# A change to a kernel

A Trainium2 kernel in raw Bass. Each change is traced through the code before it is run; then its result is given, and at the end why.

## The inputs

From the reference program:

~~~python
D_MODEL = 1024
BATCH = 1
SEQ = 256
DEPTH = 1
MEM_LEN = 256
EPS = 1e-6
S5_WIDTH = 512
S5_GROUP = 16
S5_GROUPS = S5_WIDTH // S5_GROUP
S5_STATE = 64
SGU_WIDTH = 1024
SGU_HEADS = 8
SGU_HEAD_DIM = SGU_WIDTH // SGU_HEADS
CHUNK = 128
XATTN_HEADS = 4
XATTN_HEAD_DIM = D_MODEL // XATTN_HEADS
D_FF = ((8 * D_MODEL // 3 + 255) // 256) * 256
OFF_U = S5_WIDTH
OFF_V = OFF_U + SGU_WIDTH
OFF_GA = OFF_V + SGU_WIDTH
OFF_GB = OFF_GA + D_MODEL
IN_COLS = OFF_GB + D_MODEL
DEPTH_2 = 2
GRID_W = 64
CTX_LEN = 256
HEAD_DIM = 64
BRANCH_WIDTH = D_MODEL // 2
FOURIER_GROUP_DIM = 64
FOURIER_GROUPS = BRANCH_WIDTH // FOURIER_GROUP_DIM
CONV_WIDTH = BRANCH_WIDTH
CONV_KERNEL = 31
GQA_Q_HEADS = BRANCH_WIDTH // HEAD_DIM
GQA_GROUP = 4
GQA_KV_HEADS = GQA_Q_HEADS // GQA_GROUP
DIFF_QK_DIM = HEAD_DIM
DIFF_V_DIM = 2 * HEAD_DIM
DIFF_HEADS = BRANCH_WIDTH // DIFF_V_DIM
N_BRANCH = 4
FFN_HIDDEN = -(-8 * D_MODEL // (3 * 256)) * 256
ROPE_BASE = 10000.0
Q_BLOCK = 128
LN_EPS = 1e-5
def setup_inputs(seed=0):
    out = dict(first_inputs(seed))
    for name, value in second_inputs(seed + 1).items():
        if name != "x":
            out[name + "_2"] = value
    return out
def setup_inputs(seed=0):
    import zlib
    import numpy as np
    out = dict(_drawn_inputs(seed))
    spreads = {}
    factors = {'mix_norm_g': 4.762,
     's5_lam_re': 8.0,
     's5_lam_im': 3.506,
     's5_log_step': 3.547,
     's5_b_re': 4.925,
     's5_b_im': 4.935,
     's5_c_re': 4.946,
     's5_c_im': 4.872,
     'sgu_ln_g': 8.0,
     'sgu_ln_b': 8.0,
     'sgu_bias': 7.574,
     'xattn_norm_g': 8.0,
     'mem_norm_g': 8.0,
     'ffn_norm_g': 3.892,
     'norm_mix_2': 8.0,
     'conv_b_2': 8.0,
     'conv_ln_g_2': 8.0,
     'conv_ln_b_2': 8.0,
     'q_norm_2': 8.0,
     'k_norm_2': 8.0,
     'lam_q1_2': 4.222,
     'lam_k1_2': 3.076,
     'lam_q2_2': 3.802,
     'lam_k2_2': 5.47,
     'diff_norm_2': 8.0,
     'norm_ffn_2': 6.851,
     'final_norm_2': 2.904}
    for name, (base, spread) in spreads.items():
        noise = np.random.default_rng([zlib.crc32(name.encode()), seed]).standard_normal(out[name].shape)
        drawn = base * np.exp(spread * noise) if base else spread * noise
        out[name] = __import__('jax').numpy.asarray(drawn.astype(out[name].dtype))
    for name, factor in factors.items():
        out[name] = (out[name] * factor).astype(out[name].dtype)
    return out
~~~

## The kernel

This version passes the check below. Parts that the changes do not touch are left out, as marked.

~~~python
from contextlib import ExitStack
import concourse.bass as bass
from concourse import mybir
import numpy as np
F32 = mybir.dt.float32
F32R = mybir.dt.float32r
ALU = mybir.AluOpType
ACT = mybir.ActivationFunctionType
AX = mybir.AxisListType
P = 128
T = 256
D = 1024
DC = D // P
# ... lines 14 to 16 left out
FC = F // P
# ... lines 18 to 21 left out
MEM_HEADS = 4
# ... lines 23 to 36 left out
    at = 0
# ... lines 38 to 58 left out
BANKS = {"proj0": ((0, 1), (2, 3)), "gate1": ((0,), (1,), (2,), (0,)), "proj1": ((1, 2), (0, 1)),
# ... lines 60 to 66 left out
    at, uses = 0, [0] * 4
# ... lines 68 to 83 left out
def early_order():
    fill = [("zu", 0), ("zu", 1)] + [(name, k) for name in ("mem_k", "mem_v", "zv") for k in range(4)] + [("zu", 2), ("zu", 3)]
# ... lines 86 to 91 left out
    return start, scan, fill[-1:]
# ... lines 93 to 95 left out
DENSE_AT = {x: i for i, x in enumerate([x for x in EARLY if x[0] != "ada"])}
# ... lines 97 to 106 left out
    def __init__(self, first, turn=0):
        self.first, self.turn = first, turn
# ... lines 109 to 114 left out
def build(nc, t, out, consts):
    ctx = ExitStack()
    with ctx:
        def sb(name, shape, dt=F32):
            return ctx.enter_context(nc.sbuf_tensor(name, shape, dt))
        def sem(name):
            return ctx.enter_context(nc.semaphore(name))
        raw = sb("raw", [P, RAW, UNIT])
        over = ExitStack()
        with over:
            s5h = over.enter_context(nc.sbuf_tensor("s5h", [P, 8192], F32))
        w_high = sb("w_high", [P, RAW, UNIT], F32R)
        over = ExitStack()
        with over:
            s5z = over.enter_context(nc.sbuf_tensor("s5z", [P, 4096], F32))
        w_rest = sb("w_rest", [P, REST, UNIT], F32R)
        ahead_of_n = sb("ahead_of_n", [P, 48])
        over = ExitStack()
        with over:
            n_mem = over.enter_context(nc.sbuf_tensor("n_mem", [P, DC, T], F32))
            n_x = over.enter_context(nc.sbuf_tensor("n_x", [P, DC, T], F32))
        n_high = sb("n_high", [P, DC, T], F32R)
        n_rest = sb("n_rest", [P, DC, T], F32R)
        behind_n = sb("behind_n", [P, 208])
        over = ExitStack()
        with over:
            hx = over.enter_context(nc.sbuf_tensor("hx", [P, DC, T], F32))
            hc = over.enter_context(nc.sbuf_tensor("hc", [P, DC, T], F32))
# ... lines 143 to 149 stand in the diff
        over = ExitStack()
        with over:
            ada_rows = over.enter_context(nc.sbuf_tensor("ada_rows", [P, LAYERS, P], F32))
        qd_r = sb("qd_r", [P, T], F32R)
        b_ada = sb("b_ada", [P, LAYERS, 48])
        swap = sb("swap", [P, P])
        dup = sb("dup", [P, 2, P])
        pair_ones = sb("pair_ones", [P, P])
        ones = sb("ones", [P, P])
        masks = sb("masks", [P, 4])
        cols = sb("cols", [P, NVEC])
        cols2 = sb("cols2", [P, 6])
        tapc = sb("tapc", [P, LAYERS, TAPS * HC])
        mod = sb("mod", [P, LAYERS, 96])
        modg = sb("modg", [P, LAYERS, 2, 2, DC])
        silu_c = sb("silu_c", [P, DC, 2])
        flat = sb("flat", [P, 2])
        lam = sb("lam", [P, LAYERS, 8])
        stats = sb("stats", [P, 2, 8])
        soft = sb("soft", [P, 4, 4])
        rstd = sb("rstd", [P, T])
        m = sb("m", [P, DC, T])
        gate = sb("gate", [P, DC, T])
        over = ExitStack()
        with over:
            hid_high = over.enter_context(nc.sbuf_tensor("hid_high", [P, FC, T], F32R))
            hid_rest = over.enter_context(nc.sbuf_tensor("hid_rest", [P, FC, T], F32R))
        over = ExitStack()
        with over:
            b_high = over.enter_context(nc.sbuf_tensor("b_high", [P, HC, T], F32R))
            again = ExitStack()
            with again:
                b_sq = again.enter_context(nc.sbuf_tensor("b_sq", [P, HC, T], F32))
            b_rest = over.enter_context(nc.sbuf_tensor("b_rest", [P, HC, T], F32R))
            again = ExitStack()
            with again:
                work = again.enter_context(nc.sbuf_tensor("work", [P, 9216], F32))
            work_r = over.enter_context(nc.sbuf_tensor("work_r", [P, 9216], F32R))
        over = ExitStack()
        with over:
            b_land = over.enter_context(nc.sbuf_tensor("b_land", [P, 2048], F32))
        over = ExitStack()
        with over:
            s5w = over.enter_context(nc.sbuf_tensor("s5w", [P, 11264], F32))
# ... lines 194 to 202 left out
        zu = work[:, 0:2048].rearrange("p (c t) -> p c t", c=DC)
        zv = work[:, 2048:4096].rearrange("p (a n) -> p a n", a=2)
        o_mem = work[:, 2048:4096].rearrange("p (c t) -> p c t", c=DC)
# ... lines 206 to 209 left out
        sgu_b = kv[:, 4096:5120].rearrange("p (h t) -> p h t", h=SGU_HEADS)
# ... lines 211 to 213 left out
        ln_gb = n_mem[:, :, :].rearrange("p a t -> p (a t)").rearrange("p (a n) -> p a n", a=2)
        par = n_mem[:, :, :].rearrange("p a t -> p (a t)")
        mem_kT = kv[:, 0:2048].rearrange("p (c t) -> p c t", c=DC)
        mem_v = kv[:, 2048:4096].rearrange("p (a n) -> p a n", a=2)
        kdup = kv[:, 0:1024].rearrange("p (h t) -> p h t", h=2)
# ... lines 219 to 229 stand in the diff
        def store_of(key):
            at = STORE[kind_of(key)]
            exps = [work[:, at["exp"] + i * at["step"]:at["exp"] + (i + 1) * at["step"]] for i in range(3)]
            n = 2 * at["step"]
            return exps, [work_r[:, at[x]:at[x] + n].rearrange("p (c q) -> p c q", q=T) for x in ("turned", "turned_rest")]
# ... lines 235 to 239 left out
        yb_high, yb_rest = hid_high[:, 0:DC, :], work_r[:, 2048:4096].rearrange("p (c t) -> p c t", c=DC)
# ... lines 241 to 247 left out
        s5c = kv[:, 5120:5280].rearrange("p (i n) -> p i n", i=5)
        doubled = kv[:, 4096:4608].rearrange("p (i k h n) -> p i k h n", i=2, k=4, h=2)
        squared = kv[:, 4608:4672].rearrange("p (i n) -> p i n", i=2)
# ... lines 251 to 258 left out
        L = ctx.enter_context(nc.psum_tensor("L", [P, 4, 512], F32))
        M = ctx.enter_context(nc.psum_tensor("M", [P, 4, 512], F32))
# ... lines 261 to 264 left out
        high_ready, rest_ready, unit_done = sem("high_ready"), sem("rest_ready"), sem("unit_done")
# ... lines 266 to 276 left out
        bank_free = [sem(f"bank_free{i}") for i in range(4)]
# ... lines 278 to 280 left out
        turned, turned_out = sem("turned"), sem("turned_out")
# ... lines 282 to 296 left out
        probs_T_rest, op_high, op_rest = sem("probs_T_rest"), sem("op_high"), sem("op_rest")
# ... lines 298 to 366 left out
        def after(name, b):
            return BANK_AFTER[name][b]
        def evacuated(eng, name):
            for b in range(4):
                eng.wait_ge(bank_free[b], after(name, b))
        def multiplied(eng, name):
            eng.wait_ge(unit_done, FIRST[name] + COUNT[name])
        FILL = {"mem": (), "diff": (("gate1", 0, 4), ("proj1", 0, 1)),
                "gqa": (("proj1", 1, 2), ("gate3", 0, 4), ("proj3", 0, 2), ("gate2", 0, 2))}
        AHEAD = {"mem": 0, "diff": 0, "gqa": 4}
        def fill_units(key):
            return [(key[:2] + name, k) for name, k0, k1 in FILL[kind_of(key)] for k in range(k0, k1)]
        def quarters_at(key, i):
            units, ahead, n = fill_units(key), AHEAD[kind_of(key)], len(TASKS[key])
            spread = 4 * len(units) - ahead
            at = range(ahead) if i < 0 else range(ahead + spread * i // n, ahead + spread * (i + 1) // n)
# ... lines 383 to 385 left out
        TASKS = {}
        def _tasks():
            g = group = head = 0
            for key, heads, maps in [("mem", MEM_HEADS, 1)] + [(p + k, h, n) for p in ("c0", "x0", "x1")
                                                              for k, h, n in (("diff", DIFF_HEADS, 2), ("gqa", 8, 1))]:
                tasks = []
                for h in range(heads):
                    for qt in range(2):
                        for mp in range(maps):
                            tasks.append(dict(g=g, group=group, head=head, h=h, qt=qt, map=mp,
                                              whole=mp == maps - 1, end=mp == maps - 1 and qt == 1))
# ... lines 397 to 407 left out
        def keys_of(key):
            return (0, T) if key == "mem" else (T, T) if key[0] == "c" else (0, 2 * T)
        def operand(key, what, h):
            k0, nk = keys_of(key)
            kc = slice(k0 // P, (k0 + nk) // P)
            if key == "mem":
                return {"k": mem_kT[:, 2 * h:2 * h + 2, :], "q": zu[:, 2 * h:2 * h + 2, :],
                        "v": mem_v[:, :, 2 * h * P:2 * (h + 1) * P]}[what]
            if kind_of(key) == "gqa":
                return {"k": kdup[:, h // 4, k0:k0 + nk], "q": qk[:, h // 2, :],
                        "v": vrow[:, kc, h // 4 * HEAD:(h // 4 + 1) * HEAD]}[what]
            return {"k": kdT[:, h, k0:k0 + nk], "q": dq[:, h, :], "v": vdrow[:, kc, h * P:(h + 1) * P]}[what]
        def shaped(buf, like):
            if len(like.shape) == 2:
                return buf[:, 0:like.shape[1]]
            return buf[:, 0:like.shape[1] * like.shape[2]].rearrange("p (a n) -> p a n", a=like.shape[1])
        Q_AT = {"mem": (0, 512), "gqa": (3200, 256), "diff": (4480, 256)}
        def split_of(key, what, h):
# ... lines 426 to 432 stand in the diff
                return shaped(buf[:, at + slot * w:at + (slot + 1) * w], like), shaped(work_r[:, q0 + n * qw:q0 + (n + 1) * qw], like)
            return [shaped(buf[:, at + (2 * slot + i) * w:at + (2 * slot + i + 1) * w], like) for i in range(2)]
        SPLITS, NEED = {}, {}
        def _splits():
            done = 0
            for key, tasks in TASKS.items():
                firsts = {x["h"]: i for i, x in reversed(list(enumerate(tasks)))}
# ... lines 440 to 455 stand in the diff
            l, g = grp // 3, grp % 3
            flat_rope = rope[:, :, :].rearrange("p a t -> p (a t)")
            for q in range(4):
                for s in range(2):
                    at = s * 48 + g * 16 + q * 4
# ... lines 461 to 464 left out
        def _(sp):
# ... lines 466 to 477 left out
            sp.dma_start(gate[:, :, :].rearrange("p a t -> p (a t)").rearrange("p (a n) -> p a n", a=2),
                         t["mem"][0].rearrange("(a p) n -> p a n", p=P)).then_inc(mem_in, 16)
            w_in = t["w_in"][0]
            early_from = {"xa": (w_in, 0), "zu": (w_in, HALF), "zv": (w_in, HALF + D),
# ... lines 482 to 520 left out
            def load(u, src, dst=None):
# ... lines 522 to 526 left out
                sp.dma_start(raw[:, slot, :] if dst is None else dst, src).then_inc(landed[slot], 16)
# ... lines 528 to 560 left out
            for p, l in (("c0", 0), ("x0", 0), ("c1", 1), ("x1", 1)):
# ... lines 562 to 574 left out
                other = (hx if p == "c0" else hc)[:, :, :].rearrange("p a t -> p (a t)")
                if p != "x1":
                    sp.wait_ge(h_ready, 7 if p == "c0" else 9)
                    sp.dma_start(spill, other).then_inc(spilled, 16)
# ... lines 579 to 582 left out
                if p != "x1":
                    sp.wait_ge(o_ready, NHEADS[p + "gqa"])
                    sp.wait_ge(spilled, 16 * (FULL_OF[p] + 1))
                    sp.dma_start(other, spill).then_inc(restored, 16)
                load_ffn(p + "ffn_", t["w_ffn1_2"][l], t["w_ffn3_2"][l], t["w_ffn2_2"][l])
        @block.gpsimd
        def _(pool):
# ... lines 590 to 642 left out
            for key in TASKS:
# ... lines 644 to 646 left out
                for at in range(-1, len(TASKS[key])):
                    for what, h, _, done in SPLITS[key, at]:
                        src = operand(key, what, h)
                        high, rest = split_of(key, what, h)
                        pool.wait_ge(op_high, done)
                        nc.gpsimd.tensor_tensor(rest, src, high.bitcast(F32), ALU.subtract).then_inc(op_rest, 1)
        @block.tensor
        def _(pe):
            mm = nc.tensor.matmul
            def begin(u, banks):
                pe.wait_ge(rest_ready, u.count(1))
                for b, n in banks:
                    if not isinstance(n, int) or n > 0:
                        pe.wait_ge(bank_free[b], n)
# ... lines 661 to 678 left out
            def normed_chunk(k):
                return lambda c: pe.wait_ge(n_ready, NREADY[k] + c + 1)
# ... lines 681 to 716 left out
            def cols_linear(name, before={}, chunk=None, start=0, xh=n_high, xr=n_rest):
                def one(u, j, k):
                    if isinstance(j, int) and j in before:
                        before[j]()
                    if chunk is not None and u.first == FIRST[name]:
                        first_unit(u, k, name, chunk, xh, xr)
                    else:
                        cols_unit(u, k, name, xh, xr)
                each_unit(pe, name, one, start)
            def rows_linear(name, before={}):
                def one(u, j, k):
                    if j in before:
                        before[j]()
# ... lines 730 to 738 left out
            def acc_unit(u, xh, xr, at, first, last, halfway=None):
                wh, wr = parts(u, 2)
                for c in range(2):
                    for o in range(DC):
                        if halfway is not None and c == 0 and o == DC // 2:
# ... lines 744 to 749 left out
            def acc_linear(name, xh, xr, before={}):
                first, n = FIRST[name], COUNT[name]
                if 0 in before:
                    before[0]()
                begin(Unit(first), [(b, BANK_USES[name][b]) for b in range(2)])
                def other_banks():
                    for b in range(2, 4):
                        pe.wait_ge(bank_free[b], BANK_USES[name][b])
                acc_unit(Unit(first), xh, xr, 0, True, n == 1, other_banks)
                for k in range(1, n):
                    if k in before:
                        before[k]()
                    begin(Unit(first + k), [])
                    acc_unit(Unit(first + k), xh, xr, 2 * k, False, k == n - 1)
            def turn_tokens(rows_ap, done):
                for b in range(4):
# ... lines 766 to 769 left out
                    ins.then_inc(done, 1)
            rows2 = gate[:, :, :].rearrange("p a t -> p (a t)").rearrange("p (a n) -> p a n", a=2)
            def keep_busy(n):
                for _ in range(n):
                    mm(M[:, 1, 0:T], ones[:, :], dft64[:, :], start=True, stop=True)
            def norm(k, spare=0):
                for c in range(DC):
                    pe.wait_ge(sq_ready, 4 * k + c // 2 + 1)
# ... lines 778 to 784 stand in the diff
                def score(x):
                    if x["g"] >= 2:
                        pe.wait_ge(expd, x["g"] - 1)
                    pe.wait_ge(op_rest, max(NEED[key, "k", x["h"]], NEED[key, "q", x["h"]]))
                    pairs = parts_of(x["h"], x["map"], x["qt"])
                    (kh, kr), (qh, qr) = (split_of(key, what, x["h"]) for what in "kq")
                    for i, (q, kk) in enumerate(pairs):
                        ins = product(score_bank[x["g"] % 2][:, 0:nk], qh[q], qr[q], kh[kk], kr[kk], i == 0, i == len(pairs) - 1)
                    ins.then_inc(scores, 1)
                def score_maps(x, y):
                    if x["g"] >= 2:
                        pe.wait_ge(expd, x["g"])
                    pe.wait_ge(op_rest, max(NEED[key, "k", x["h"]], NEED[key, "q", x["h"]]))
                    (kh, kr), (qh, qr) = (split_of(key, what, x["h"]) for what in "kq")
                    for i, (qq, kk) in enumerate(((qh, kh), (qr, kh), (qh, kr))):
                        for z in (x, y):
                            (q, k), = parts_of(z["h"], z["map"], z["qt"])
# ... lines 802 to 804 left out
                def turn(i, x):
# ... lines 806 to 808 left out
                    if i < 4:
                        pe.wait_ge(bank_free[3], after(before, 3))
# ... lines 811 to 814 left out
                def values(x):
                    pe.wait_ge(probs_T_rest, x["group"] + 1)
                    pe.wait_ge(op_rest, NEED[key, "v", x["h"]])
                    if x["head"]:
                        pe.wait_ge(o_ready, x["head"])
                    if x["h"] in clear:
                        clear[x["h"]]()
                    vh, vr = split_of(key, "v", x["h"])
                    for dst, sl in values_of(x["h"], head_bank):
                        for c in range(nk // P):
                            ins = product(dst, vh[:, c, sl], vr[:, c, sl], th[:, c, :], tr[:, c, :], c == 0, c == nk // P - 1)
                    ins.then_inc(attended, 1)
# ... lines 827 to 833 stand in the diff
                    score(tasks[1])
                for i, x in enumerate(tasks):
                    if i + 2 < len(tasks) and not maps:
                        score(tasks[i + 2])
                    for name, k, q in quarters_at(key, i):
                        quarter_unit(name, k, q)
                    if i + 2 < len(tasks) and maps and i % 2:
                        score_maps(tasks[i + 1], tasks[i + 2])
                    if between is not None:
                        between(i)
# ... lines 844 to 850 left out
            def token_sums(k, bank):
                for c in range(DC):
                    pe.wait_ge(sq_ready, 4 * k + c // 2 + 1)
                    ins = mm(L[:, bank, 0:T], ones[:, :], m[:, c, :], start=c == 0, stop=c == DC - 1)
# ... lines 855 to 861 left out
            def early_cols(x, acts, chunk=None):
                w, bank = early_begin(x)
                if chunk is None:
                    for o in range(2):
                        for c in range(DC):
                            ins = mm(bank[:, o * T:(o + 1) * T], w[:, c, o * P:(o + 1) * P], acts[:, c, :], start=c == 0, stop=c == DC - 1)
                else:
                    for c in range(DC):
                        chunk(c)
                        for o in range(2):
                            ins = mm(bank[:, o * T:(o + 1) * T], w[:, c, o * P:(o + 1) * P], acts[:, c, :],
                                     start=c == 0 and o == 0, stop=c == DC - 1, skip_group_check=True)
                ins.then_inc(early_done, 1)
            def early_rows(x, acts):
                w, bank = early_begin(x)
                for a in range(2):
                    for c in range(DC):
                        ins = mm(bank[:, a * T:(a + 1) * T], acts[:, c, a * P:(a + 1) * P], w[:, c, :], start=c == 0, stop=c == DC - 1)
# ... lines 880 to 892 left out
            def late_modulation(kc, slot, dst, done):
# ... lines 894 to 896 left out
                ins.then_inc(done, 1)
# ... lines 898 to 1025 left out
            cols_linear("gate_a", before=mid_hooks("gate_a"))
            pe.wait_ge(branch_ready, 2)
            acc_linear("proj_a", b_high, b_rest, before=mid_hooks("proj_a"))
            cols_linear("gate_b", before=mid_hooks("gate_b"))
            cols_linear("proj_b", before=mid_hooks("proj_b"), chunk=split_chunk(0), xh=yb_high, xr=yb_rest)
# ... lines 1031 to 1045 stand in the diff
                    pe.wait_ge(late_rows_in, 16 * 8 * 3)
                nc.tensor.transpose(M[:, bank, 0:96], ada_rows[0:96, l, :], ident[0:96, 0:96]).then_inc(mod_turned, 1)
            cols_linear("mem_o", before={1: lambda: turn_modulation(0, 2), 2: lambda: pe.wait_ge(ada_row, ADA_GROUPS)}, chunk=split_chunk(2))
            pe.wait_ge(mod_ready, 1)
            rows_m = m[:, :, :].rearrange("p a t -> p (a t)").rearrange("p (a n) -> p a n", a=2)
            def feed_forward(pre):
                k, next_ = FFN_NORM[pre], NEXT_NORM.get(pre)
                norm(k, 10)
                cols_linear(pre + "ffn_up", chunk=normed_chunk(k))
                if pre == "":
                    pe.wait_ge(ctx_in, 16)
                    turn_tokens(rows_m, turned)
                all_hid = FC // 2 * (HID_OF[pre] + 1)
                before = {0: lambda: pe.wait_ge(hid_ready, all_hid - 1), FC // 2 - 1: lambda: pe.wait_ge(hid_ready, all_hid)}
                if next_:
                    before[6] = lambda: norm(next_)
                acc_linear(pre + "ffn_down", hid_high, hid_rest, before=before)
            feed_forward("")
            for num, (p, l, s) in enumerate(PASSES):
# ... lines 1065 to 1068 left out
                first_chunk = normed_chunk(NORM_OF[p])
                def fourier_heads():
                    evacuated(pe, p + "four")
# ... lines 1072 to 1086 left out
                def turn_v():
                    evacuated(pe, p + "kv")
# ... lines 1089 to 1149 left out
                def head_read(k):
                    pe.wait_ge(o_ready, NHEADS[p + "diff"] - DIFF_HEADS + k)
# ... lines 1152 to 1185 left out
            for b in range(4):
# ... lines 1187 to 1191 left out
                ins.then_inc(turned, 1)
        @block.scalar
        def _(act):
            A = nc.scalar.activation
            def linear(name, one, beside={}, start=0):
                def step(u, j, k):
                    ahead_high(act, u, UNITS)
                    if one is not None:
                        act.wait_ge(unit_done, u.count(1))
                        ins = one(j, k, u)
                        if ins is not None:
                            ins.then_inc(bank_free[k % 4], 1)
                    if isinstance(j, int) and j in beside:
                        beside[j]()
                each_unit(act, name, step, start)
            def out_to(name, dst, func=ACT.Copy, scale=1.0, beside={}, start=0):
                linear(name, lambda j, k, u: A(dst[:, 2 * j:2 * j + 2, :].rearrange("p a t -> p (a t)"), L[:, k % 4, :], func,
                                               scale=scale), beside, start)
# ... lines 1210 to 1212 left out
            def squares_of(k, h):
# ... lines 1214 to 1217 left out
                for b in range(4):
                    if k in BEFORE_NORM:
                        act.wait_ge(bank_free[b], after(BEFORE_NORM[k], b))
# ... lines 1221 to 1230 left out
            def norm(k, h, shift, split=True):
                squares_of(k, h)
                root_of(k)
                if split:
                    highs_of(k, shift)
            def split_high_of(src, sem_, base, scale=1.0, b0=0, b1=4, dst=n_high):
                for b in range(b0, b1):
                    act.wait_ge(sem_, base + b + 1)
                    A(dst[:, 2 * b:2 * b + 2, :], src[:, 2 * b:2 * b + 2, :], ACT.Copy, scale=scale).then_inc(n_high_ready, 1)
            def gate_out(name, k):
# ... lines 1241 to 1243 left out
                bank = BANKS[name[2:]][k][0] if at else k
                A(gate[:, 2 * k:2 * k + 2, :].rearrange("p a t -> p (a t)"), L[:, bank, :], ACT.Tanh,
                  scale=0.5).then_inc(bank_free[bank], 1)
            def unit_ended(name, k, more=True):
                if name[2:6] == "gate":
# ... lines 1249 to 1260 stand in the diff
                            act.wait_ge(attended, x["head"])
                        src = operand(key, what, h)
                        A(split_of(key, what, h)[0], src, ACT.Copy).then_inc(op_high, 1)
                def exponentials(i, x):
                    act.wait_ge(neg_max, x["g"] + 1)
                    if i >= 3:
                        act.wait_ge(probs_T, tasks[i - 3]["group"] + 1)
                    A(exps[i % 3][:, 0:nk], score_bank[x["g"] % 2][:, 0:nk], ACT.Exp, bias=soft[:, x["g"] % 4, 0:1],
                      accum_out=soft[:, x["g"] % 4, 2:3]).then_inc(expd, 1)
                def turned_high(x):
                    act.wait_ge(probs_T, x["group"] + 1)
                    if x["qt"] == 0 and x["head"]:
# ... lines 1273 to 1280 stand in the diff
                    split(i)
                    if i + 1 < len(tasks):
                        exponentials(i + 1, tasks[i + 1])
                    if i and tasks[i - 1]["whole"]:
                        turned_high(tasks[i - 1])
                    for name, k in ended_at(key, i - 1):
                        unit_ended(name, k)
                    if i in beside:
                        beside[i]()
                turned_high(tasks[-1])
                for name, k in ended_at(key, len(tasks) - 1):
                    unit_ended(name, k)
# ... lines 1293 to 1312 left out
            A(rows[:, 9, :], rows[:, 7, :], ACT.Sin, scale=0.5).then_inc(s5_act, 1)
            A(rows[:, 10, :], rows[:, 3, :], ACT.Tanh, scale=0.5).then_inc(s5_act, 1)
# ... lines 1315 to 1322 left out
            for i in range(2):
                for g in range(2):
                    A(cblk[:, i, :, g, :], craw[:, i, :, :], ACT.Copy, scale=masks[:, 2 * i + g:2 * i + g + 1]).then_inc(s5_cblk, 1)
# ... lines 1326 to 1339 left out
            def early(x):
# ... lines 1341 to 1348 left out
                bank = L[:, DENSE_AT[x] % 2, :]
                if name == "zv":
                    A(zv[:, 0, k * T:(k + 1) * T], bank[:, 0:T], ACT.Gelu_apprx_tanh, accum_out=soft[:, 0, k:k + 1])
                    A(zv[:, 1, k * T:(k + 1) * T], bank[:, T:2 * T], ACT.Gelu_apprx_tanh, accum_out=soft[:, 1, k:k + 1]).then_inc(early_out, 1)
# ... lines 1353 to 1358 left out
                A(dst, src, ACT.Gelu_apprx_tanh if name == "zu" else ACT.Copy).then_inc(early_out, 1)
# ... lines 1360 to 1379 left out
            for b in range(8):
# ... lines 1381 to 1389 left out
                if b == 5:
# ... lines 1391 to 1393 left out
                    act.dma_start(kv[:, 4096:5120], t["sgu_bias"].rearrange("o h t -> o (h t)").partition_broadcast(P)).then_inc(sgu_in, 16)
# ... lines 1395 to 1414 left out
            def glu_out(j, k, u):
                for b in range(2):
                    A(ln_square[:, 512 * b:512 * (b + 1)], L[:, b, :], ACT.Sigmoid).then_inc(bank_free[b], 1)
# ... lines 1418 to 1420 left out
            out_to("gate_a", gate, ACT.Sigmoid)
            linear("proj_a", None)
            act.wait_ge(merged, 4)
            out_to("gate_b", gate, ACT.Sigmoid, beside={1: lambda: split_high_of(zu, sgu_out, 0, dst=yb_high)})
            def merged_high(b):
                multiplied(act, "gate_b")
                split_high_of(m, merged, 4, b0=b, b1=b + 1)
            linear("proj_b", None, {b + 1: (lambda b=b: merged_high(b)) for b in range(3)})
            merged_high(3)
            linear("out", None)
# ... lines 1431 to 1439 stand in the diff
            ada_out(5, L[:, 2, :])
            linear("mem_o", None)
            def feed_forward(pre, h, shift):
                norm(FFN_NORM[pre], h, shift)
                if pre == "":
# ... lines 1445 to 1447 left out
                def one(j, k2, u):
# ... lines 1449 to 1451 left out
                    buf = (k2 // 2) % 2
# ... lines 1453 to 1457 left out
                    A(gate[:, 4 * buf:4 * buf + 2, :].rearrange("p a t -> p (a t)"), L[:, k2 % 4, :], ACT.Silu).then_inc(up_act, 1)
                    return None
                first, n = FIRST[pre + "ffn_up"], COUNT[pre + "ffn_up"]
                def step(u, j, k2):
# ... lines 1462 to 1465 left out
                for j in range(4):
                    step(Unit(first + j), j, j)
# ... lines 1468 to 1475 left out
                for j in range(n // 4 * 4, n):
                    step(Unit(first + j), j, j % 4)
                k = NEXT_NORM.get(pre)
                if k is None:
# ... lines 1480 to 1487 left out
            for num, (p, l, s) in enumerate(PASSES):
# ... lines 1489 to 1493 left out
                def doubled_out(num, bank):
                    at = T * PASSES[num][2]
                    act.wait_ge(kd_dup, 2 * num + 2)
                    A(kdup[:, :, at:at + T], M[:, bank, :].rearrange("p (h t) -> p h t", h=2), ACT.Copy).then_inc(kd_dupc, 1)
# ... lines 1498 to 1559 left out
                def head_square(c):
                    act.wait_ge(o_ready, NHEADS[p + "diff"] - 3 + c)
# ... lines 1562 to 1583 left out
                act.wait_ge(o_ready, NHEADS[p + "gqa"])
# ... lines 1585 to 1601 left out
        def _(dve):
# ... lines 1603 to 1608 left out
            def linear(name, one=None, beside={}, start=0, until={}):
                def step(u, j, k):
                    ahead_rest(dve, u, UNITS)
                    if isinstance(j, int) and j in until:
                        until[j]()
                    if one is not None:
                        dve.wait_ge(unit_done, u.count(1))
                        one(j, k, u)
                    if isinstance(j, int) and j in beside:
                        beside[j]()
                each_unit(dve, name, step, start)
            def mean_of(k):
                dve.wait_ge(sum_ready, k + 1)
                V.tensor_scalar(rstd[:, :], M[:, 0, 0:T], 1.0 / D, EPS, ALU.mult, ALU.add).then_inc(ms_ready, 1)
# ... lines 1623 to 1651 left out
            def turn_out(h, base):
                for b in range(4):
                    dve.wait_ge(turned, base + b + 1)
# ... lines 1655 to 1659 left out
            def n_split(src, count, scale=None, b0=0, b1=4, to_high=n_high, to_rest=n_rest):
                for b in range(b0, b1):
                    dve.wait_ge(n_high_ready, count + b + 1)
                    rest, x, high = to_rest[:, 2 * b:2 * b + 2, :], src[:, 2 * b:2 * b + 2, :], to_high[:, 2 * b:2 * b + 2, :].bitcast(F32)
                    if scale is None:
                        V.tensor_tensor(rest, x, high, ALU.subtract).then_inc(m_split, 1)
                    else:
                        V.scalar_tensor_tensor(rest, x, scale, high, ALU.mult, ALU.subtract).then_inc(m_split, 1)
            def merge_unit(name, k):
# ... lines 1669 to 1671 left out
                for x, (bank, used) in enumerate(UNIT_USES[name, k]):
# ... lines 1673 to 1678 left out
                    dve.wait_ge(bank_free[gate_bank], gate_used + 1)
                    V.scalar_tensor_tensor(g if at else mm_, g, 1.0, L[:, bank, :], ALU.add, ALU.mult).then_inc(bank_free[bank], 1)
                    dve.wait_ge(bank_free[bank], used + 1)
# ... lines 1682 to 1690 left out
            def add_to_h(name, h, gain, beside={}):
                def one(j, k, u):
# ... lines 1693 to 1695 left out
                    ins.then_inc(bank_free[k % 4], 1)
                linear(name, one, beside)
                evacuated(dve, name)
                dve.sem_inc(h_ready, 1)
            def merge_rows(name, first, beside={}):
# ... lines 1701 to 1704 left out
                for b in range(5):
                    if b < 4:
                        V.tensor_tensor(pair(m if first else gate, b), pair(gate, b), L[:, b, :], ALU.mult).then_inc(bank_free[b], 1)
                    if b:
                        dve.wait_ge(bank_free[b - 1], after(name, b - 1))
                        if first:
# ... lines 1711 to 1717 stand in the diff
                def negative_max(x):
                    dve.wait_ge(scores, x["g"] + 1)
                    V.tensor_reduce(soft[:, x["g"] % 4, 0:1], score_bank[x["g"] % 2][:, 0:nk], AX.X, ALU.max,
                                    negate=True).then_inc(neg_max, 1)
                def normalise(i, x):
# ... lines 1723 to 1726 left out
                    if negl is None:
                        V.tensor_scalar(e, e, soft[:, s, 3:4], None, ALU.mult).then_inc(probs, 1)
                    elif x["map"] == 0:
                        link(V.tensor_scalar(e, e, soft[:, s, 3:4], None, ALU.mult))
                    else:
                        first = exps[(i - 1) % 3][:, 0:nk]
                        link(V.tensor_scalar(soft[:, s, 1:2], soft[:, s, 3:4], negl, None, ALU.mult))
                        V.scalar_tensor_tensor(first, e, soft[:, s, 1:2], first, ALU.mult, ALU.add).then_inc(probs, 1)
                def turned_rest(x):
                    dve.wait_ge(probs_T_high, x["group"] + 1)
                    at = slice(x["qt"] * P, (x["qt"] + 1) * P)
                    V.tensor_tensor(tr[:, 0:nk // P, at], turned_bank[x["group"] % 2][:, 0:nk].rearrange("p (c q) -> p c q", q=P),
                                    th[:, 0:nk // P, at].bitcast(F32), ALU.subtract).then_inc(probs_T_rest, 1)
# ... lines 1740 to 1747 stand in the diff
                        head_out(tasks[i - 2])
                    if i and tasks[i - 1]["whole"]:
                        turned_rest(tasks[i - 1])
                    if kind_of(key) == "diff":
                        for y in tasks[i + 1:i + 3] if i % 2 else ():
                            negative_max(y)
                    elif i + 2 < len(tasks):
                        negative_max(tasks[i + 2])
                    if i == 0 and kind_of(key) == "diff":
# ... lines 1757 to 1761 left out
                turned_rest(tasks[-1])
# ... lines 1763 to 1766 left out
            def step(ins):
# ... lines 1768 to 1781 left out
            C3 = float(2 * np.pi - C1 - C2)
# ... lines 1783 to 1798 left out
            def token_mean(k, bank):
                dve.wait_ge(sum_ready, k + 1)
                V.tensor_scalar(rstd[:, :], L[:, bank, 0:T], 1.0 / D, EPS, ALU.mult, ALU.add).then_inc(ms_ready, 1)
# ... lines 1802 to 1879 left out
            for b in range(8):
# ... lines 1881 to 1894 left out
                if b == 7:
                    dve.wait_ge(early_out, DENSE_AT["zv", 3] + 1)
                    link(V.tensor_reduce(stats[:, :, 0:1], soft[:, 0:2, :], AX.X, ALU.add))
                    V.tensor_scalar(stats[:, :, 1:2], stats[:, :, 0:1], -1.0 / D, None, ALU.mult).then_inc(ln_sum, 1)
# ... lines 1899 to 1916 left out
            V.tensor_scalar(stats[:, :, 3], stats[:, :, 2], 1.0 / D, EPS, ALU.mult, ALU.add).then_inc(ln_sum, 1)
# ... lines 1918 to 1938 left out
            evacuated(dve, "glu")
# ... lines 1940 to 1942 left out
            def gated():
                for b in range(4):
                    dve.wait_ge(sgu_mm, b + 1)
                    x = zu[:, 2 * b:2 * b + 2, :].rearrange("p a t -> p (a t)")
# ... lines 1947 to 1952 left out
            evacuated(dve, "gate_a")
            merge_rows("proj_a", True)
            def modulation_out(l, bank):
                dve.wait_ge(mod_turned, l + 1)
                for s in range(2):
                    link(V.tensor_tensor(mod[:, l, s * 48:(s + 1) * 48], M[:, bank, s * 48:(s + 1) * 48], b_ada[:, l, :], ALU.add))
# ... lines 1959 to 1965 left out
            linear("gate_b", beside={2: lambda: n_split(zu, NHIGH_EVENTS["yb"], to_high=yb_high, to_rest=yb_rest)})
            def proj_b_out(j, k, u):
                g, mm_ = (x[:, 2 * j:2 * j + 2, :].rearrange("p a t -> p (a t)") for x in (gate, m))
                if j == 0:
                    evacuated(dve, "gate_b")
                V.tensor_tensor(g, g, L[:, k, :], ALU.mult).then_inc(bank_free[k], 1)
                dve.wait_ge(bank_free[k], after("proj_b", k))
                V.tensor_tensor(mm_, mm_, g, ALU.add).then_inc(merged, 1)
                if j:
                    n_split(m[:, :, :], NHIGH_EVENTS["merged"], b0=j - 1, b1=j)
            linear("proj_b", proj_b_out)
            n_split(m[:, :, :], NHIGH_EVENTS["merged"], b0=3)
            one = lambda c: flat[:, 1:2]
# ... lines 1979 to 1986 stand in the diff
                norm(FFN_NORM[pre], h, gain, shift)
                first, cnt = FIRST[pre + "ffn_up"], COUNT[pre + "ffn_up"]
                base = FC // 2 * HID_OF[pre]
                steps = n[0]
                def pair(i, k2, gates, done):
# ... lines 1992 to 2000 left out
                    dve.wait_ge(dve_step, done + 1)
                    dve.sem_inc(bank_free[k2 - 1], 1)
                    dve.sem_inc(bank_free[k2], 1)
                    V.tensor_copy(hi_, hh).then_inc(dve_step, 1)
                    dve.wait_ge(dve_step, done + 2)
# ... lines 2006 to 2028 left out
                if next_ is None:
# ... lines 2030 to 2038 left out
                for b in range(4):
# ... lines 2040 to 2042 left out
                    ins.then_inc(bank_free[b], 1)
# ... lines 2044 to 2150 left out
                linear(p + "kv", beside={0: lambda: taps(9, 3)})
# ... lines 2152 to 2181 left out
                attention(p + "diff", lambda h_, bank: V.tensor_copy(oT[:, h_, :], bank[:, 0:T]), lam[:, l, 5:6],
                          {1: conv_centre, 7: conv_mean_square, 9: conv_scale, 11: conv_split, 15: lambda: head_means(0)})
# ... lines 2184 to 2201 left out
            for b in range(4):
                dve.wait_ge(turned, 4 + b + 1)
# ... lines 2204 to 2254 left out
~~~

## The check

Each version is built for the chip and then run in the instruction-level simulator with its race detector on. The run must end, and the outputs must be finite and agree with the reference within bounds. A version can fail by a data race, a semaphore race, a deadlock, NaN or inf, wrong values, a read of memory that it has not written, or a refusal by the build. The simulator fills memory that was never written with NaN and refuses most reads of bytes that still belong to an earlier tile.

## Change 1, to the kernel above

~~~diff
--- before.py
+++ after.py
@@ -143,7 +143,10 @@
         hx_r = sb("hx_r", [P, DC, T], F32R)
         hc_r = sb("hc_r", [P, DC, T], F32R)
         spill = nc.dram_tensor("spill", (P, DC * T), F32).ap()
-        kv = sb("kv", [P, 5632])
+        over = ExitStack()
+        with over:
+            kv = over.enter_context(nc.sbuf_tensor("kv", [P, 5632], F32))
+        kv_r = sb("kv_r", [P, 5632], F32R)
         ident = sb("ident", [P, P])
         dft64 = sb("dft64", [P, 2 * P])
         rope = sb("rope", [P, 2, T])
@@ -219,11 +222,11 @@
         vrow = kv[:, 1024:1536].rearrange("p (a n) -> p a n", a=4)
         kdT = kv[:, 1536:3584].rearrange("p (h t) -> p h t", h=HC)
         vdrow = kv[:, 3584:5632].rearrange("p (a n) -> p a n", a=4)
-        STORE = {"mem": dict(k=("w", 4096), v=("w", 5120), q=("w", 6144), turned=7168, turned_rest=7680, exp=8192, step=256),
+        STORE = {"mem": dict(k=("c", 0), v=("w", 4096), q=("w", 6144), turned=7168, turned_rest=7680, exp=8192, step=256),
                  "gqa": dict(k=("h", 0), v=("h", 1024), q=("h", 1536), turned_rest=1024, exp=5504, turned=7040, step=512),
                  "diff": dict(k=("h", 0), v=("w", 0), q=("q", 0), turned_rest=1024, exp=5504, turned=7040, step=512)}
         SHARE = {"mem": dict(k=1, q=1, v=1), "gqa": dict(k=4, q=2, v=4), "diff": dict(k=1, q=1, v=1)}
-        BUFFERS = {"mem": dict(k=1, q=2, v=1), "gqa": dict(k=1, q=2, v=1), "diff": dict(k=2, q=1, v=1)}
+        BUFFERS = {"mem": dict(k=MEM_HEADS, q=2, v=MEM_HEADS), "gqa": dict(k=1, q=2, v=1), "diff": dict(k=2, q=1, v=1)}
         WORDS = {"mem": dict(k=512, q=512, v=512), "gqa": dict(k=512, q=256, v=256), "diff": dict(k=512, q=256, v=512)}
         def kind_of(key):
             return key if key == "mem" else key[2:]
@@ -426,7 +429,12 @@
             kind, like = kind_of(key), operand(key, what, h)
             n, w, (home, at) = h // SHARE[kind][what], WORDS[kind][what], STORE[kind][what]
             other = hx_r if key[0] == "c" else hc_r
-            buf = {"w": work_r, "q": qd_r, "h": other[:, :, :].rearrange("p a t -> p (a t)")}[home]
+            buf = {"w": work_r, "q": qd_r, "h": other[:, :, :].rearrange("p a t -> p (a t)"),
+                   "c": hc_r[:, :, :].rearrange("p a t -> p (a t)")}[home]
+            if key == "mem" and what != "q":
+                rest = {"k": kv_r[:, 0:2048].rearrange("p (c t) -> p c t", c=DC)[:, 2 * h:2 * h + 2, :],
+                        "v": kv_r[:, 2048:4096].rearrange("p (a n) -> p a n", a=2)[:, :, 2 * h * P:2 * (h + 1) * P]}[what]
+                return shaped(buf[:, at + h * w:at + (h + 1) * w], like), rest
             slot = n % BUFFERS[kind][what]
             if what == "q":
                 q0, qw = Q_AT[kind]
@@ -440,16 +448,18 @@
                 kind = kind_of(key)
                 for at in range(-1, len(tasks)):
                     events = []
-                    for what in "kqv":
+                    operands = [(what, h) for what in "kqv" for h in range(0, len(firsts), SHARE[kind][what])]
+                    if kind == "mem":
+                        operands.sort(key=lambda x: x[1])
+                    for what, h in operands:
                         share, held = SHARE[kind][what], BUFFERS[kind][what]
-                        for h in range(0, len(firsts), share):
-                            free = h - (held - 1) * share
-                            when = firsts[free] + (1 if what == "v" else -2) if free > 0 else -1
-                            if when == at:
-                                done += 1
-                                events.append((what, h, tasks[firsts[max(free, 0)]], done))
-                                for i in range(share):
-                                    NEED[key, what, h + i] = done
+                        free = h - (held - 1) * share
+                        when = firsts[free] + (1 if what == "v" else -2) if free > 0 else -1
+                        if when == at:
+                            done += 1
+                            events.append((what, h, tasks[firsts[max(free, 0)]], done))
+                            for i in range(share):
+                                NEED[key, what, h + i] = done
                     SPLITS[key, at] = events
         _splits()
         def rows_to_columns(eng, grp, landed_):
@@ -778,7 +788,7 @@
                     ins = mm(M[:, 0, 0:T], ones[:, :], m[:, c, :], start=c == 0, stop=c == DC - 1)
                 ins.then_inc(sum_ready, 1)
                 keep_busy(spare)
-            def attention(key, before, parts_of, values_of, beside={}, clear={}, between=None):
+            def attention(key, before, parts_of, values_of, beside={}, clear={}, between=None, ahead=None):
                 tasks = TASKS[key]
                 nk = keys_of(key)[1]
                 exps, (th, tr) = store_of(key)
@@ -827,7 +837,9 @@
                 for name, k, q in quarters_at(key, -1):
                     quarter_unit(name, k, q)
                 maps = kind_of(key) == "diff"
-                if maps:
+                if ahead is not None:
+                    ahead(lambda: (score(tasks[0]), score(tasks[1])))
+                elif maps:
                     score_maps(tasks[0], tasks[1])
                 else:
                     score(tasks[0])
@@ -1031,15 +1043,15 @@
             cols_linear("out", before=mid_hooks("out"), chunk=split_chunk(1))
             norm(2, 6)
             mid("norm", 2)
-            cols_linear("mem_q", chunk=normed_chunk(2))
-            evacuated(pe, "mem_q")
             def fill(i):
                 pe.wait_ge(fill_in[i % 2], 16 * (i // 2 + 1))
+                if i == 0:
+                    evacuated(pe, "mem_q")
                 late_modulation(i, fill_slot[i % 2], L[:, 2, :], fill_done)
             attention("mem", "mem_q",
                       lambda h, mp, qt: [((slice(None), c, slice(qt * P, (qt + 1) * P)), (slice(None), c)) for c in range(2)],
                       lambda h, bank: [(bank[:, d * T:(d + 1) * T], slice(d * P, (d + 1) * P)) for d in range(2)],
-                      between=fill)
+                      between=fill, ahead=lambda scores_: cols_linear("mem_q", before={3: scores_}, chunk=normed_chunk(2)))
             def turn_modulation(l, bank):
                 pe.wait_ge(ada_rows_in, 16 * 8 * 3)
                 if l:
@@ -1249,12 +1261,14 @@
                     gate_out(name, k)
                 if more:
                     ahead_high(act, Unit(FIRST[name] + k + 1), UNITS)
-            def attention(key, beside={}):
+            def attention(key, beside={}, ahead=None):
                 nk = keys_of(key)[1]
                 exps, (th, tr) = store_of(key)
                 tasks = TASKS[key]
-                def split(at):
+                def split(at, only=None):
                     for what, h, x, _ in SPLITS[key, at]:
+                        if only is not None and h != only:
+                            continue
                         if what != "v" and x["g"]:
                             act.wait_ge(scores, x["g"])
                         if what == "v" and x["head"]:
@@ -1273,8 +1287,11 @@
                         act.wait_ge(attended, x["head"])
                     A(th[:, 0:nk // P, x["qt"] * P:(x["qt"] + 1) * P],
                       turned_bank[x["group"] % 2][:, 0:nk].rearrange("p (c q) -> p c q", q=P), ACT.Copy).then_inc(probs_T_high, 1)
-                split(-1)
-                exponentials(0, tasks[0])
+                if ahead is None:
+                    split(-1)
+                    exponentials(0, tasks[0])
+                else:
+                    ahead(lambda h: split(-1, h), lambda: exponentials(0, tasks[0]))
                 if kind_of(key) == "diff":
                     ahead_high(act, Unit(FIRST[fill_units(key)[0][0]]), UNITS)
                 for i, x in enumerate(tasks):
@@ -1431,9 +1448,13 @@
             norm(2, hx, lambda c: flat[:, 0:1])
             act.wait_ge(mid_done, 8)
             ada_out(4, M[:, 2, :])
-            out_to("mem_q", zu, scale=float(D // MEM_HEADS) ** -0.5)
-            evacuated(act, "mem_q")
-            attention("mem")
+            def mem_q_out(split, first):
+                def rounded(j):
+                    act.wait_ge(bank_free[j], after("mem_q", j))
+                    split(j)
+                out_to("mem_q", zu, scale=float(D // MEM_HEADS) ** -0.5,
+                       beside={0: lambda: rounded(0), 1: lambda: rounded(1), 2: lambda: (rounded(2), first()), 3: lambda: rounded(3)})
+            attention("mem", ahead=mem_q_out)
             multiplied(act, "mem_q")
             split_high_of(o_mem, o_ready, 0)
             act.wait_ge(fill_done, 8)
@@ -1711,7 +1732,7 @@
                             dve.sem_inc(merged, 1)
                         else:
                             V.tensor_tensor(pair(m, b - 1), pair(m, b - 1), pair(gate, b - 1), ALU.add).then_inc(merged, 1)
-            def attention(key, out_of, negl=None, beside={}):
+            def attention(key, out_of, negl=None, beside={}, ahead=None):
                 nk = keys_of(key)[1]
                 exps, (th, tr) = store_of(key)
                 tasks = TASKS[key]
@@ -1740,8 +1761,11 @@
                 def head_out(x):
                     dve.wait_ge(attended, x["head"] + 1)
                     out_of(x["h"], head_bank).then_inc(o_ready, 1)
-                negative_max(tasks[0])
-                negative_max(tasks[1])
+                if ahead is None:
+                    negative_max(tasks[0])
+                    negative_max(tasks[1])
+                else:
+                    ahead(lambda: (negative_max(tasks[0]), negative_max(tasks[1])))
                 for i, x in enumerate(tasks):
                     normalise(i, x)
                     if (key, i - 2) in END_OF:
@@ -1979,8 +2003,8 @@
             zero = lambda c: flat[:, 0:1]
             add_to_h("out", hx, one)
             norm(2, hx, lambda c: col("xattn_norm_g", c), zero)
-            linear("mem_q")
-            attention("mem", lambda h, bank: V.tensor_copy(o_mem[:, 2 * h:2 * h + 2, :].rearrange("p a t -> p (a t)"), bank))
+            attention("mem", lambda h, bank: V.tensor_copy(o_mem[:, 2 * h:2 * h + 2, :].rearrange("p a t -> p (a t)"), bank),
+                      ahead=lambda first: linear("mem_q", beside={2: first}))
             n_split(o_mem, NHIGH_EVENTS["o_mem"])
             add_to_h("mem_o", hx, one, {1: lambda: modulation_out(0, 2)})
             def feed_forward(pre, h, gain, shift, out_gain):
~~~

### Trace

1. Hunks in order.
- `kv` moves into an `over` stack; `kv_r`, F32R, same shape, follows.
- STORE/BUFFERS for mem: k high goes to home "c" (`hc_r`), v high to `work_r` 4096, q stays at 6144; k and v hold four heads.
- `split_of`: mem k and v take slot h, with rests in `kv_r`.
- `_splits`: one flat operand list, sorted by head for mem.
- PE `attention` gains `ahead`. The mem_q matmuls run inside it, with two scores before unit 3; `evacuated(pe, "mem_q")` moves into `fill(0)`.
- ACT: `split(at, only)` and `mem_q_out`, with splits per unit and the first exponential after unit 2.
- DVE: `linear("mem_q", beside={2: first})` with two `negative_max`.

2. Does `kv_r` cover exactly `kv`? `kv` takes 5632 words, its stack closes, and `kv_r` takes 5632 words at the freed place. This is the form of `n_mem`/`n_high`. Net growth is zero bytes, so `ident` and later tensors do not move.

3. Mem layout in words. v high: 4096 + 512h, so 4096..6143. q high: slots 6144 and 6656, ending at 7168. turned is 7168..7679, turned_rest 7680..8191, exp 8192..8959. Nothing overlaps, and `o_mem` at 2048..4095 is clear. k high is `hc_r` 0..2047, exactly its size. The q rest stays at `work_r` 512h, over `zu` head h.

4. Do the new rests fit their sources? k rest is `kv_r[:, 0:2048]` chunks 2h:2h+2, [P,2,256], the same bytes as `mem_kT` for head h. v rest is columns 256h..256h+255 of both rows, the bytes of `mem_v` for head h. Pool subtracts in place, element onto the same element. ACT must have read the source first: `pool.wait_ge(op_high, done)` follows the ACT copy of that event. Heads use disjoint columns, so head 0's rest spoils no later source. The operands are SBUF on Pool, which is allowed; the output is F32R, written by the engine before PE reads it.

5. Event numbering by hand. Tasks: 8, firsts 0, 2, 4, 6. For k and v, held = 4, so free = h-3 is at most 0 and when = -1. For q, free = h-1: h=0,1 at -1; h=2 at firsts[1]-2 = 0; h=3 at firsts[2]-2 = 2. Order at -1: k0=1, q0=2, v0=3, k1=4, q1=5, v1=6, k2=7, v2=8, k3=9, v3=10. Then q2=11, q3=12. The sort is stable, so k, q, v stay in order within a head. ACT with `only`=0,1,2,3 emits the same sequence, and Pool walks the same list. The total for mem remains 12, so later keys' numbers are unchanged; for them the flattened loop visits what, then h, as before.

6. Does ACT read `zu` too soon? In step j, `out_to` writes `zu` chunks 2j, 2j+1 and increments `bank_free[j]`. `rounded(j)` then waits `bank_free[j]` at `after("mem_q", j)`, then splits q_j. That is a wait on the producer's completion. For j=2 and 3 only k and v are split; q2 comes in `split(0)` after step 2's wait, and q3 in `split(2)` after step 3's. This also replaces the removed `evacuated(act, ...)` bank by bank.

7. Is a q slot reused early? q2 takes slot 0 with x = tasks[2], g=2: ACT waits scores >= 2, so both head-0 scores have finished. q3 takes slot 1 with x = tasks[4]: scores >= 4, reached by PE at i=1. PE needs q2 (op_rest 11) at i=2, and q3 at i=4. No cycle.

8. Can the overlap hang? PE: units 0, 1, 2, then score 0 and 1 waiting op_rest >= 2, then unit 3. op_rest 2 needs ACT's step 0 only, which needs unit_done of unit 0. DVE step 2: `ahead_rest`, then negative_max waits scores 1 and 2, which PE gives before unit 3. ACT step 2: evacuate, rounded(2), then exponential 0 waits neg_max >= 1, which DVE gives. ACT step 3 waits unit 3, issued behind the scores. Unit 3's rest may be made in DVE step 3, after negative_max; the scores do not need it. A cycle would need DVE's step 2 `ahead_rest` to depend on ACT's step 3 high; both bodies are left out, though each is called with the same unit at the start of a step. PE needs rest for unit 2 earlier than that. No cycle is visible.

9. PSUM: can scores land in a bank still in use by mem_q? `score_bank` is left out. Fill units run beside later attentions in L banks 0, 1 and 2 (`gate1`, `proj1`), and `turn` guards bank 3 itself with `bank_free[3]`. This points to scores in M. `mean_of` reads M bank 0 on DVE, before norm 2's `n_high` and `n_rest` exist and so before unit 0. `ada_out(4, M[:, 2, :])` is on ACT ahead of `out_to`, and the scores follow ACT's later op_high through Pool. Those readers are ordered.

10. Does the fill overwrite L bank 2 early? `fill(0)` calls `evacuated(pe, "mem_q")` before `late_modulation` writes `L[:, 2, :]`, and later fills follow it on PE. The wait on `fill_in` placed before it holds up nothing mem_q's unit 3 needs, since that unit is already issued. Turned banks wait for bank 3 while i < 4.

11. Are `hc_r` bytes free? The residual for the context is built in `feed_forward("")`: `turn_tokens(rows_m, turned)` follows mem attention on PE, and DVE's turn-out waits `turned`. So k-high reads complete first. The spill and restore of `hc` come after c0. Whether `fill_slot` or an early view sits in `hc` is in left-out lines; early views would have been consumed before norm 2, while a fill slot there would be a genuine conflict. Nothing printed places it there.

12. Are `work` 4096..7167 free now that v and q highs come one to four units earlier? The previous version used the same range right after mem_q. The earlier users that feed glu and sgu have results that pass through "out" and `norm(2)` before unit 0. PE's reads of `yb_rest` ended likewise. ACT's exponential 0 writes 8192..8447 under the same chain.

13. Are `kv` 0..4095 now read longer than before? PE reads the rests until the last `values`. Printed rewriters of `kdup`, `vrow` and others are in the later passes, whose norms follow mem_o. An unseen DMA gated on op_rest would matter, but none is printed.

14. Remaining waits: score 2 waits expd >= 1, supplied by exponential 0 in step 2. `values` waits NEED v (3, 6, 8, 10), all from step -1. `turned_high` and `head_out` are unchanged. `exponentials(1)` waits neg_max 2, given at the same DVE point.

15. Weighing: no printed line yields a fault. The riskiest new access is the k high in `hc_r`; its later overwrite is closed by PE order through `turned`, while the fill slots' home remains unseen. The overlap is closed by `before={3: scores_}` matching DVE's and ACT's hooks at 2. The forecast is a pass, with residual risk of a race or wrong values from an unseen tenant of `hc`.

Verdict before the run: it passes the check (chance of passing: 82 in 100).

### Result

The version passed the check. It also gave the right result on a Trainium2 chip.

## Why change 1 passed

A near version failed with a data race:

~~~text
RaceCondition: Single-core race (core 0)
READ(work) without proper synchronization with prior op WRITE(work) which is Activation instruction #187, but this READ is only synchronized with Activation instructions through #185.
Prior Instruction I-16172 : ACT Activation wait:S[unit_done]>=20 out=[dt.float32@work_set:[[9216, 128], [1, 512]]] in=[dt.float32@L_set:[[2048, 128], [1, 512]], 0, 0.0625, 0] func=ActivationFunctionType.Copy  update:S[bank_free0]++1
Current Instruction I-16174 : ACT Activation out=[dt.float32r@work_r_set+6144:[[9216, 128], [1, 512]]] in=[dt.float32@work_set:[[9216, 128], [1, 512]], 0, 1, 0] func=ActivationFunctionType.Copy  update:S[op_high]++1
~~~

From that version to this one:

~~~diff
--- before.py
+++ after.py
@@ -1450,6 +1450,9 @@
             ada_out(4, M[:, 2, :])
             def mem_q_out(split, first):
+                def rounded(j):
+                    act.wait_ge(bank_free[j], after("mem_q", j))
+                    split(j)
                 out_to("mem_q", zu, scale=float(D // MEM_HEADS) ** -0.5,
-                       beside={0: lambda: split(0), 1: lambda: split(1), 2: lambda: (split(2), first()), 3: lambda: split(3)})
+                       beside={0: lambda: rounded(0), 1: lambda: rounded(1), 2: lambda: (rounded(2), first()), 3: lambda: rounded(3)})
             attention("mem", ahead=mem_q_out)
             multiplied(act, "mem_q")
~~~

The easiest place to break is head 0's query split. In step 0 of mem_q, `out_to` writes `zu`, a view of `work`, and ACT's next work in `beside` reads those bytes. `rounded(j)` first does `act.wait_ge(bank_free[j], after("mem_q", j))`. The evacuating copy makes that increment itself when it completes, so the wait orders the write before `split(j)`.

The near version called `split(0)` directly. Its message fits these lines. The prior instruction, I-16172, copies 512 elements of `L` into `work` with scale 0.0625, which is 256 to the power -0.5, and increments `bank_free0`. I-16174 reads the same 512 elements of `work` and writes `work_r_set+6144`, the q high buffer, incrementing `op_high`. Both are ACT instructions, and the read is "only synchronized with Activation instructions through #185", while the write is #187. Head 0's key split stands between them in the event order and supplies no wait on #187.

The deciding rule comes from the message: queue order on ACT does not order a read after a write. The Trainium skill's VectorE page agrees, reporting a stale ScalarE accumulator output used as the next `scale` operand.

PE's hook before unit 3 meets the ACT and DVE hooks after unit 2, so the overlap does not hang.

The trace in hindsight. The forecast was right, and step 6 decided it: it names the `bank_free[j]` wait as one on the producer's completion.

Step 12 is false in this. "one to four units earlier": the q and v splits of head 0 move from after unit 3 to after unit 0, three units, and q of head 1 moves two. The v splits of heads 1 to 3 move out of the attention loop, from tasks 3, 5 and 7, and the q splits of heads 2 and 3 do not move. "used the same range" is true: with one buffer each, the old k high and rest filled 4096..5119 and the old v high and rest filled 5120..6143, by the last `return` of `split_of`.

Steps 9, 11, 12 and 13 rested partly on left-out lines; placing the scores in M was inferred. The pass settles for the checker the doubts about `ahead_rest`, a tenant of `hc_r`, and unseen rewriters of `kv`.

To carry over. When operand splits are moved in between an ACT engine's own evacuations, check that each split comes after a wait or an explicit drain that covers the copy that wrote its source, since ACT issue order alone was reported as a race here.
